# A change to a kernel

A Trainium2 kernel in raw Bass. Each change is traced through the code before it is run; then its result is given, and at the end why.

## The inputs

From the reference program:

~~~python
D_MODEL = 2048
BATCH = 1
SEQ = 256
DEPTH = 1
CHUNK = 64
MLSTM_HEADS = 8
MLSTM_WIDTH = D_MODEL
MLSTM_HEAD_DIM = MLSTM_WIDTH // MLSTM_HEADS
QK_CONV_WIDTH = 4
POOL_GROUPS = 4
POOL_WIDTH = D_MODEL // 2
POOL_GROUP_DIM = POOL_WIDTH // POOL_GROUPS
POOL_WINDOWS = (2, 4, 8, 16)
RMS_EPS = 1e-6
IN_SPLITS = (MLSTM_WIDTH, MLSTM_WIDTH, MLSTM_WIDTH, MLSTM_WIDTH, MLSTM_WIDTH,
             MLSTM_HEADS, MLSTM_HEADS, POOL_WIDTH, POOL_WIDTH, D_MODEL, D_MODEL)
IN_WIDTH = 5 * MLSTM_WIDTH + 2 * MLSTM_HEADS + 2 * POOL_WIDTH + 2 * D_MODEL
N_META = 16
D_MIX = D_MODEL
Q_BLOCK = 128
ROPE_THETA = 10000.0
A_HEADS = 8
A_QK_DIM = 64
A_V_DIM = 2 * A_QK_DIM
A_WIDTH = A_HEADS * A_V_DIM
B_HEADS = 8
B_Q_LORA = 512
B_KV_LORA = 256
B_NOPE = 128
B_ROPE = 64
B_V_DIM = 128
B_WIDTH = B_HEADS * B_V_DIM
A_Q_COLS = A_HEADS * 2 * A_QK_DIM
A_K_COLS = A_HEADS * 2 * A_QK_DIM
A_V_COLS = A_WIDTH
A_G_COLS = A_WIDTH
B_CQ_COLS = B_Q_LORA
B_CKV_COLS = B_KV_LORA
def setup_inputs(seed=0):
    out = dict(first_inputs(seed))
    for name, value in second_inputs(seed + 1).items():
        if name != "x":
            out[name + "_2"] = value
    return out
def setup_inputs(seed=0):
    import zlib
    import numpy as np
    out = dict(_drawn_inputs(seed))
    spreads = {}
    factors = {'mlstm_i_bias': 64.0,
     'qk_conv_b': 8.0,
     'mlstm_norm_w': 2.725,
     'attn_norm_w_2': 6.274,
     'diff_lambda_2': 2.871,
     'diff_subln_w_2': 32.357,
     'mla_q_norm_w_2': 8.0,
     'mla_kv_norm_w_2': 8.0,
     'final_norm_w_2': 8.195}
    for name, (base, spread) in spreads.items():
        noise = np.random.default_rng([zlib.crc32(name.encode()), seed]).standard_normal(out[name].shape)
        drawn = base * np.exp(spread * noise) if base else spread * noise
        out[name] = jnp.asarray(drawn.astype(out[name].dtype))
    for name, factor in factors.items():
        out[name] = (out[name] * factor).astype(out[name].dtype)
    return out
~~~

## The kernel

This version passes the check below. Parts that the changes do not touch are left out, as marked.

~~~python
import math
import numpy as np
import concourse.bass as bass
from concourse import mybir
F32 = mybir.dt.float32
F32R = mybir.dt.float32r
ACT = mybir.ActivationFunctionType
ALU = mybir.AluOpType
AX = mybir.AxisListType
P = 128
D = 2048
S = 256
META = 16
L2 = S + META
KC = D // P
TOK = S // P
H = 8
HD = D // H
VW = HD + 1
EPS = 1e-6
LAM0 = 0.8 - 0.6 * math.exp(-0.3 * 0)
MLA_SCALE = (128 + 64) ** -0.5
COLS = 512
SLOT_KC = 2
SLOT = SLOT_KC * COLS
RING = 4
LEAD = 3
# ... lines 28 to 67 left out
LAYOUTS = slot_layouts()
# ... lines 69 to 81 left out
SMALL, SMALL_W = packed((
# ... lines 83 to 86 left out
CONST, CONST_W = packed((
    ("ones", 128), ("dmask", 384), ("inv", 64), ("rel", KEYS),
    ("slope", 8), ("cos", L2), ("sin", L2), ("rot", 128)))
def build_program(nc, ctx, x, meta, w_stream, w_gates, pool_w, small_in, const_in, post_w, final_w, out):
    x1_dram = nc.dram_tensor("x1_kept", (P, TOK, D), F32, kind="Internal").ap()
    BASE = 16512
    R_X, R_C, R_Y, R_Z, R_V, R_T = 51200, 86016, 118784, 151552, 167936, 184384
    KB4 = 4096
    def sb(name, shape, dt, offset):
        return nc.alloc_sbuf_tensor_at(name, shape, dt, offset=BASE + offset)
# ... lines 97 to 102 left out
    xh = sb("xh", [P, KC, S], F32R, R_X)
    xl = sb("xl", [P, KC, S], F32R, R_X + 16384)
# ... lines 105 to 129 left out
    work = [sb(f"work{b}", [P, 4, S], F32, R_T + b * 4352) for b in range(4)]
# ... lines 131 to 135 left out
    cqn = sb("cqn", [P, TOK, COLS], F32, R_T)
    sqs = sb("sqs", [P, COLS], F32, R_T + 4352)
    sqk = sb("sqk", [P, 2, L2], F32, R_T + 4352)
    diagk = sb("diagk", [P, L2], F32, R_T + 2 * 4352)
    stat = sb("stat", [P, 144], F32, T4)
    x2h = sb("x2h", [P, KC, L2], F32R, R_X)
    x2l = sb("x2l", [P, KC, L2], F32R, R_X + 17408)
    metan = sb("metan", [META, D], F32, R_V)
    metasq = sb("metasq", [META, D], F32, R_T)
    metat = sb("metat", [P, KC, META], F32, R_V + 8192)
    aq = sb("aq", [P, H, S], F32, R_C)
    ak = sb("ak", [P, H, L2], F32, R_C + 8192)
    kn = sb("kn", [P, H, L2], F32, R_C + 16896)
# ... lines 149 to 154 left out
    qn = sb("qn", [P, H, S], F32, R_Y + 24576)
    ckvf = sb("ckvf", [P, 3, L2], F32, R_Z)
    avt = sb("avt", [P, H, L2], F32, R_Z + 4608)
    gates = sb("gates", [P, KC, S], F32, R_Z)
# ... lines 159 to 174 left out
    yn = sb("yn", [P, TOK, D], F32, R_C)
    finalw = sb("finalw", [P, D], F32, R_C + 16384)
    x1r = sb("x1r", [P, TOK, D], F32, R_Y)
    ps = nc.alloc_psum_tensor("ps", [P, 8, 512], F32)
    def sm(name, a=0, n=None):
        lo, hi = SMALL[name]
        return small[:, lo + a:lo + a + (n or hi - lo - a)]
    def cn(name, a=0, n=None, p=P):
# ... lines 183 to 192 stand in the diff
        if name not in sems:
            sems[name] = ctx.enter_context(nc.semaphore(name))
        return sems[name]
    raw_in = [sem(f"raw_in{r}") for r in range(RING)]
    wh_done = sem("wh_done")
    split_done = sem("split_done")
    slots_done = sem("slots_done")
    s_tile = sem("first_tile_summed")
    psum_free = [sem("psum_free0"), sem("psum_free1")]
# ... lines 202 to 210 left out
    FIRST_G = group_numbers()
    def pe_group(pe, n, frees, out_at, moving, tiles, tokens, ring=0, kcs=KC, cols=COLS, before=None,
                 chunk=lambda kc: kc, first_tile_early=False, like=None):
        hi, lo = moving
# ... lines 215 to 217 left out
        for k, turn_of in steps:
# ... lines 219 to 230 left out
            for c in range(SLOT_KC):
# ... lines 232 to 241 left out
                else:
                    two = tokens.stop - tokens.start <= S
                    for j in range(cols // P):
                        f = slice(j * P, (j + 1) * P)
                        st = a and (j % 2 == 0 or not two)
                        free(c, j)
                        pe.matmul(out_at(j), whr[:, c, f], hi[:, kc, tokens], start=st, stop=False,
                                  skip_group_check=True)
                        pe.matmul(out_at(j), whr[:, c, f], lo[:, kc, tokens], start=False, stop=False,
                                  skip_group_check=True)
                        last = pe.matmul(out_at(j), wlr[:, c, f], hi[:, kc, tokens], start=False, stop=z,
                                         skip_group_check=True)
            if not tiles or turn_of[-1] == len(tiles) - 1:
                last.then_inc(slots_done, 1)
            elif k == kcs // SLOT_KC - 1:
                last.then_inc(s_tile, 1)
    def half_bank(parity):
        return lambda j: ps[:, 2 * parity + j // 2, (j % 2) * S:(j % 2) * S + S]
    def whole_bank(first, width=COLS):
        return lambda m: ps[:, first + m, 0:width]
    def banks(parity):
        return ps[:, 2 * parity:2 * parity + 2, :].rearrange("p b (j s) -> p (b j) s", j=2)
    s_x, s_small, s_const, s_wg = [sem("x_in0"), sem("x_in1")], sem("small_in"), sem("const_in"), sem("wg_in")
    s_x_squares, s_x_mean, s_rstd, s_x_normed = sem("x_squares"), sem("x_mean"), sem("x_rstd"), sem("x_normed")
    s_x_turned, s_x_high, s_x_low = sem("x_turned"), sem("x_high"), sem("x_low")
# ... lines 267 to 278 left out
    s_ga, s_gb, s_merged = sem("ga_sigmoid"), sem("gb_sigmoid"), sem("merged")
    s_out_squares, s_post, s_x_again = sem("out_squares"), sem("post_w_in"), sem("x_again")
    s_out_mean, s_out_rstd, s_x1 = sem("out_mean"), sem("out_rstd"), sem("x1_done")
    s_out = sem("stored")
# ... lines 283 to 291 stand in the diff
    s_cqs, s_cqm, s_cqr, s_cqn, s_cqt, s_cql = (sem("cq_squares"), sem("cq_mean"), sem("cq_rstd"),
                                                sem("cq_normed"), sem("cq_turned"), sem("cq_low"))
    s_avt, s_avm, s_avn = sem("av_kept"), sem("av_turned"), sem("av_done")
    s_qpr, s_qpm, s_qp, s_l1, s_l2, s_lam = (sem("qp_raw"), sem("qp_rotated"), sem("qp_done"), sem("lambda_sums"), sem("lambda_exp"),
                                                   sem("lambda_done"))
    s_gsum, s_gs, s_gate = sem("gate_summed"), sem("gate_sigmoid"), sem("gate_done")
    pair = {name: sem("pair_" + name) for name in (
        "queries", "scores_d", "scores_m", "max_d", "exp_d", "mix", "max_m", "exp_m", "turned_d", "kept_d",
        "sums_d", "squares", "mean", "rstd", "scale", "normed_d", "back_d", "out_d", "turned_m", "kept_m",
# ... lines 301 to 307 left out
    def _(sp):
# ... lines 309 to 315 left out
        with sp.Fori(1, SLOTS // RING) as i:
            for r in range(RING):
                sp.wait_ge(split_done, i * RING + (r - RING + 1))
                sp.dma_start(raw[r][:, :, :], w_stream[bass.ds(i * RING + r, 1), :, :, :].rearrange(
                    "o p c n -> p (o c) n")).then_inc(raw_in[r], 16)
        for n in range(SLOTS - SLOTS % RING, SLOTS):
            sp.wait_ge(split_done, n - RING + 1)
            sp.dma_start(raw[n % RING][:, :, :], w_stream[n]).then_inc(raw_in[n % RING], 16)
# ... lines 324 to 328 left out
        sp.wait_ge(s_xkept, 16)
        sp.wait_ge(s_out, 4 * 16)
    @block.tensor
# ... lines 332 to 340 stand in the diff
                if m == TOK - 1:
                    last.then_inc(s, 1)
        last_block = [(m, 3) for m in range(TOK)]
        by_feature(xn, s_x_normed, s_x_turned, [(m, b) for m in range(TOK) for b in range(3)])
        def groups(name, i, moving, token_kinds=(), before=None):
            kinds = dict((a, b) for a, b, _ in STAGES)[name]
# ... lines 347 to 350 left out
            for j, kind in enumerate(kinds):
                by_token = kind in token_kinds
                pe_group(pe, FIRST[name] + i * per + off,
                         [(psum_free[j % 2], FIRST_G[name] // 2 + i * (len(kinds) // 2) + j // 2, 0)],
                         whole_bank(2 * (j % 2)) if by_token else half_bank(j % 2), moving[kind],
                         [slice(m * P, (m + 1) * P) for m in range(TOK)] if by_token else None, slice(0, S),
                         kcs=slots_of(kind) * SLOT_KC, like=FIRST[name] + one * per + off,
                         first_tile_early=name == "WO" and not in_loop and (i, j) == (1, 1), before=before and (lambda k, j=j, kind=kind: before(j, kind, k)))
                off += slots_of(kind)
        X, Y, Z = (xh, xl), (yh, yl), (zh, zl)
# ... lines 361 to 367 stand in the diff
        pe.wait_ge(s_wgl, 1)
        for kc in range(KC):
            o = ps[0:GATE_W, 4, 0:S]
            pe.matmul(o, wgh[:, kc, :], xh[:, kc, :], start=kc == 0, stop=False)
            pe.matmul(o, wgl[:, kc, :], xh[:, kc, :], start=False, stop=False)
            last = pe.matmul(o, wgh[:, kc, :], xl[:, kc, :], start=False, stop=kc == KC - 1)
# ... lines 374 to 432 left out
        def merged_there(i, j, k):
            pe.wait_ge(s_merged, (k * SLOT_KC + SLOT_KC - 1) // 4 + 1)
            if i == 1 and j == 0 and k == 2:
                pe.wait_ge(s_meta_normed, 1)
                for c in range(KC):
                    last = turn(ps[:, 6, c * META:(c + 1) * META], metan[:, c * P:(c + 1) * P], META)
# ... lines 439 to 442 left out
        uses = [FIRST_G["CKQ"] // 2, FIRST_G["CKQ"] // 2]
        X2 = (x2h, x2l)
# ... lines 445 to 457 stand in the diff
            for parity in parities:
                uses[parity] += 1
        n = FIRST["CKQ"]
        pe_group(pe, n, [(psum_free[0], uses[0], 0)], whole_bank(0), X2, xtok, None, before=x2_there)
        used(0)
        pe_group(pe, n + GROUP, [(psum_free[1], uses[1], 0)], whole_bank(2, L2), X2, None, slice(0, L2), cols=384)
        used(1)
        def second(stage, j, k):
# ... lines 466 to 472 left out
            if stage == "AK" and j == 0 and k == 7:
                pe.wait_ge(s_ckd, 1)
                pe.matmul(ps[:, 6, 0:L2], cn("ones"), diagk[:, :], start=True, stop=True).then_inc(s_ckb, 1)
            if stage == "AV" and j == 0 and k == 2:
                pe.wait_ge(s_ckl, 1)
                pe.matmul(ps[:, 7, 0:L2], cn("rot"), ckvf[:, 2, :], start=True, stop=True).then_inc(s_krm, 1)
# ... lines 479 to 484 left out
            if stage == "AQ" and k == 3:
                pe.wait_ge(s_avt, j + 1)
# ... lines 487 to 646 left out
    def _(act):
        def drain():
            act.drain()
        def split(n, r, layout):
            act.wait_ge(raw_in[r], 16 * slot_turn(n, r) + 16)
            wait(act, slots_done, n - RING + 1)
            act.activation(slot_view(wh_at[r], layout), raw[r][:, :, :], ACT.Copy).then_inc(wh_done, 1)
        act.sem_inc(s_head_kept, 1)
        for m in range(TOK):
            act.wait_ge(s_x[m], 16)
# ... lines 657 to 674 stand in the diff
            act.wait_ge(s_y_summed, 2 * q + m + 1)
            act.activation(sqs[:, :], yn[:, m, q * COLS:(q + 1) * COLS], ACT.Square,
                           accum_out=stat[:, 12 + 4 * m + q:13 + 4 * m + q])
            act.drain().then_inc(s_y_squares, 1)
        def evac(kind, k, i, j, done):
            if kind == "qk":
                q = i * 2 + j
                if k == 0:
                    act.wait_ge(slots_done, done)
                    wait(act, s_qk, q)
                    for jj in range(4):
                        last = act.activation(
                            work[0][:, jj, :], banks(j)[:, jj, :], ACT.Identity,
                            bias=small[:, bass.ds(SMALL["conv_b"][0] + q * 4 + jj, 1)],
                            scale=small[:, bass.ds(SMALL["conv_w"][0] + q * 16 + 4 * jj + 3, 1)])
                    last.then_inc(s_conv_first, 1)
                if k == 3:
                    act.wait_ge(s_conv, q + 1)
                    act.activation(work[1][:, :, :], work[0][:, :, :], ACT.Sigmoid).then_inc(s_conv_sigmoid, 1)
            if kind == "v" and k == 0:
                act.wait_ge(slots_done, done)
# ... lines 696 to 700 left out
                last.then_inc(psum_free[j], 1)
            if kind == "o" and k == 0:
                act.wait_ge(slots_done, done)
# ... lines 704 to 706 left out
                act.activation(work[0][:, :, :], banks(0), ACT.Sigmoid).then_inc(psum_free[0], 1)
            if kind == "z" and k == 0:
                act.wait_ge(slots_done, done)
                act.activation(work[1][:, :, :], banks(1), ACT.Sigmoid).then_inc(s_z_sigmoid, 1)
            if kind == "u" and k == 0:
                act.wait_ge(slots_done, done)
                wait(act, s_pool, i)
                act.wait_ge(s_pad, 1)
                act.activation(upad[:, :, META:META + S], banks(0), ACT.Copy).then_inc(s_u_kept, 1)
                act.drain().then_inc(psum_free[0], 1)
            if kind == "zb" and k == 0:
                act.wait_ge(slots_done, done)
                act.wait_ge(s_y, 4)
                wait(act, s_yb_done, i)
                act.activation(work[1][:, :, :], banks(1), ACT.Sigmoid).then_inc(s_zb_sigmoid, 1)
            if kind == "ga" and k == 0:
                act.wait_ge(slots_done, done)
                wait(act, s_merged, i)
                if isinstance(i, int):
                    act.wait_ge(s_yb_done, 2)
                act.activation(work[0][:, :, :], banks(0), ACT.Sigmoid).then_inc(s_ga, 1)
                act.drain().then_inc(psum_free[0], 1)
            if kind == "gb" and k == 0:
                act.wait_ge(slots_done, done)
                act.activation(work[1][:, :, :], banks(0), ACT.Sigmoid).then_inc(s_gb, 1)
                act.drain().then_inc(psum_free[0], 1)
            if kind == "wo" and k == 0:
                act.wait_ge(slots_done, done)
                act.wait_ge(s_merged, 4)
                for m in range(TOK):
                    out_squares(i * 2 + j, m)
# ... lines 738 to 766 stand in the diff
                act.drain().then_inc(psum_free[0], 1)
                act.sem_inc(s_qpr, 1)
            if kind == "uv" and k == 0:
                act.wait_ge(slots_done, done)
                c = slice((j - 2) * COLS, (j - 1) * COLS)
                act.activation(vbn[:, 0:2, c], ps[:, 0:2, :], ACT.Copy)
                act.drain().then_inc(psum_free[0], 1)
                act.activation(vbn[0:META, 2, c], ps[0:META, 2, :], ACT.Copy)
                act.drain().then_inc(psum_free[1], 1)
            if kind == "g" and k == (1 if isinstance(i, int) and i == 3 else 3):
                act.wait_ge(s_gsum, i + 1)
                wait(act, s_gate, i)
                act.activation(work[0][:, :, :], gates[:, bass.ds(i * 4, 4), :], ACT.Sigmoid).then_inc(s_gs, 1)
# ... lines 780 to 786 left out
        def quarter(p, k, odd, late):
# ... lines 788 to 795 left out
            if k == 0:
                if first >= 1 and not late:
                    act.wait_ge(pair["scale"], p)
                    for m in range(TOK):
                        act.activation(ond[:, m, :], ps[:, 7, m * P:(m + 1) * P], ACT.Copy,
                                       scale=stat[:, b1 + 24 + m:b1 + 25 + m])
# ... lines 802 to 804 left out
                    for m in range(TOK):
                        act.activation(onm[:, m, :], ps[:, 6, m * P:(m + 1) * P], ACT.Copy,
                                       scale=stat[:, b1 + 32 + m:b1 + 33 + m])
# ... lines 808 to 821 left out
            if k == 3 and here and not late:
# ... lines 823 to 825 left out
                for m in range(TOK):
                    act.activation(ond[:, m, :], ps[:, 7, m * P:(m + 1) * P], ACT.Square,
                                   scale=stat[:, b + 12 + 2 * m:b + 13 + 2 * m],
                                   accum_out=stat[:, b + 18 + m:b + 19 + m])
# ... lines 830 to 835 stand in the diff
                act.activation(metasq[:, :], metan[:, :], ACT.Square, accum_out=stat[0:META, 24:25])
                act.drain().then_inc(s_meta_squares, 1)
            if kind == "ak" and j == 0 and k == 3:
# ... lines 839 to 844 left out
            if kind == "qk" and isinstance(i, int) and j == 0 and k == 4:
                act.wait_ge(s_wg, 16)
                act.activation(wgh[:, :, :], wg[:, :, :], ACT.Copy).then_inc(s_wgh, 1)
# ... lines 848 to 855 left out
            if kind == "v" and i == 1 and j == 0 and k == 5:
                act.wait_ge(s_gate_scanned, 1)
                act.activation(rows[:, 2, :], rows[:, 2, :], ACT.Exp, scale=-1.0).then_inc(s_gate_bound, 1)
            if kind in ("o", "z"):
# ... lines 860 to 863 left out
                if k == 4:
                    act.wait_ge(s_head_denominator, h + 1)
                    for m in range(TOK):
                        last = act.activation(ps[:, 5, m * S:m * S + S], ps[:, 6 + m, 0:HD], ACT.Square,
                                              scale=stat[:, 2 + m:3 + m], accum_out=stat[:, 4 + m:5 + m])
                    act.drain().then_inc(s_head_squares, 1)
                if k == 7:
                    act.wait_ge(s_head_turned, h + 1)
# ... lines 872 to 901 stand in the diff
            if kind == "w2" and i == 0 and j == 0 and k < 2:
                quarter(H, k, 0, True)
            if kind == "g" and isinstance(i, int) and i == 3 or kind == "w2" and i == 0 and j == 0:
                for turn, b in enumerate(OUT_ORDER):
                    if (kind, k) == HIGH_AT[turn]:
                        act.wait_ge(s_out_gated, turn + 1)
                        act.activation(oh[:, 4 * b:4 * b + 4, :], gates[:, 4 * b:4 * b + 4, :], ACT.Copy).then_inc(
                            s_out_high, 1)
        run(act, split, evac, attend, attend_late, {"CKQ": between})
# ... lines 911 to 913 left out
    def _(dve):
        tt, ts, stt = dve.tensor_tensor, dve.tensor_scalar, dve.scalar_tensor_tensor
        def drain():
            dve.drain()
        def split(n, r, layout):
            dve.wait_ge(wh_done, n + 1)
            tt(slot_view(wl_at[r], layout), raw[r][:, :, :], slot_view(wh_at[r], layout).bitcast(F32),
               ALU.subtract).then_inc(split_done, 1)
        for m in range(TOK):
            dve.wait_ge(s_x_squares, m + 1)
            ts(stat[:, m:m + 1], stat[:, m:m + 1], 1.0 / D, EPS, ALU.mult, ALU.add).then_inc(s_x_mean, 1)
            dve.wait_ge(s_rstd, m + 1)
# ... lines 926 to 940 stand in the diff
            dve.tensor_copy(hi, src)
            drain()
            tt(lo, src, hi.bitcast(F32), ALU.subtract).then_inc(s, 1)
        def y_sum(q, m):
            c = slice(q * COLS, (q + 1) * COLS)
            tt(yn[:, m, c], ps[:, 2 * (1 - q % 2) + m, :], x1r[:, m, c], ALU.add).then_inc(s_y_summed, 1)
        def evac(kind, k, i, j, done):
            if kind == "qk":
                q = i * 2 + j
                if k < 3:
# ... lines 951 to 957 left out
                    if k == 2:
                        last.then_inc(psum_free[j], 1)
# ... lines 960 to 962 left out
                if k == 4:
                    dve.wait_ge(s_conv_sigmoid, q + 1)
                    tt(qk[:, bass.ds(q * 4, 4), :], work[0][:, :, :], work[1][:, :, :], ALU.mult).then_inc(s_qk, 1)
            if kind == "z":
                t = work[2]
                if k == 1:
                    dve.wait_ge(s_z_sigmoid, i + 1)
                    tt(t[:, :, :], banks(1), work[1][:, :, :], ALU.mult).then_inc(psum_free[1], 1)
# ... lines 971 to 984 left out
            if kind == "u":
# ... lines 986 to 998 left out
                if k == 3:
# ... lines 1000 to 1006 left out
                    tt(pooled[:, :, 0:16], work[3][:, :, 0:16], u[:, :, META:META + 16], ALU.subtract).then_inc(
                        s_pool, 1)
                    drain()
            if kind == "zb":
                t = work[2]
                if k == 1:
                    dve.wait_ge(s_zb_sigmoid, i + 1)
                    tt(t[:, :, :], banks(1), work[1][:, :, :], ALU.mult).then_inc(psum_free[1], 1)
# ... lines 1015 to 1024 left out
            if kind == "pa" and k == 0:
                dve.wait_ge(slots_done, done)
                dve.wait_ge(s_ga, i + 1)
                tt(work[2][:, :, :], banks(1), work[0][:, :, :], ALU.mult).then_inc(psum_free[1], 1)
            if kind == "pb":
                if k == 0:
                    dve.wait_ge(slots_done, done)
                    dve.wait_ge(s_gb, i + 1)
                    tt(work[3][:, :, :], banks(1), work[1][:, :, :], ALU.mult).then_inc(psum_free[1], 1)
                    drain()
                if k == 1:
                    tt(work[2][:, :, :], work[2][:, :, :], work[3][:, :, :], ALU.add)
                    drain()
                if k == 2:
                    split_high_low(mh[:, bass.ds(i * 4, 4), :], ml[:, bass.ds(i * 4, 4), :], work[2][:, :, :], s_merged)
                    drain()
            if kind == "wo" and k == 1:
                q = i * 2 + j
                dve.wait_ge(s_out_squares, q + 1)
                dve.wait_ge(s_post, 16)
                c = slice(q * COLS, (q + 1) * COLS)
# ... lines 1046 to 1062 stand in the diff
                tt(g, g, work[0][:, :, :], ALU.mult).then_inc(s_gate, 1)
                drain()
            if kind == "w2" and k == 0:
                dve.wait_ge(slots_done, done)
# ... lines 1067 to 1069 left out
        def quarter(p, k, odd, late):
# ... lines 1071 to 1074 left out
            if k == 0 and not late:
                if first >= 1:
                    dve.wait_ge(pair["rstd"], p)
                    tt(stat[:, b1 + 24:b1 + 26], stat[:, b1 + 12:b1 + 16].rearrange("p (t c) -> p t c", c=2)[:, :, 0],
                       stat[:, b1 + 22:b1 + 24], ALU.mult).then_inc(pair["scale"], 1)
                if here:
# ... lines 1081 to 1088 left out
                    ts(stat[:, b + 4:b + 8], stat[:, b:b + 4], -0.125, None, ALU.mult).then_inc(pair["max_d"], 1)
# ... lines 1090 to 1109 left out
            if k == 1 and late:
                if here:
# ... lines 1112 to 1115 left out
                    for t, (lo, w) in enumerate(segs):
                        dve.tensor_reduce(stat[:, b + 26 + t:b + 27 + t], pm[odd][:, lo:lo + w], AX.X, ALU.max)
                    drain()
                    ts(stat[:, b + 28:b + 30], stat[:, b + 26:b + 28], -MLA_SCALE, None, ALU.mult).then_inc(
                        pair["max_m"], 1)
            if k == 3 and here and not late:
                dve.wait_ge(pair["exp_m"], p + 1)
                dve.reciprocal(stat[:, b + 32:b + 34], stat[:, b + 30:b + 32]).then_inc(pair["inverse_m"], 1)
                dve.wait_ge(pair["squares"], p + 1)
# ... lines 1125 to 1130 stand in the diff
                    ts(stat[0:META, 24:25], stat[0:META, 24:25], 1.0 / D, EPS, ALU.mult, ALU.add).then_inc(s_meta_mean, 1)
                if i == 1 and k == 0:
                    dve.wait_ge(s_meta_rstd, 1)
                    ts(metan[:, :], metan[:, :], stat[0:META, 25:26], None, ALU.mult).then_inc(s_meta_normed, 1)
                if i == 1 and k == 5:
# ... lines 1136 to 1141 stand in the diff
                tt(lt, lp[:, :, 0, :], lp[:, :, 1, :], ALU.mult)
                drain()
                dve.tensor_reduce(stat[:, 40:42], lt, AX.X, ALU.add).then_inc(s_l1, 1)
            if kind == "ak" and j == 0 and k == 7:
                dve.wait_ge(s_l2, 1)
                tt(stat[:, 42:43], stat[:, 41:42], stat[:, 40:41], ALU.subtract)
                drain()
                ts(stat[:, 42:43], stat[:, 42:43], -LAM0, None, ALU.add).then_inc(s_lam, 1)
            if kind == "ak" and j == 0 and k == 3:
                dve.wait_ge(s_cksum, 1)
                ts(stat[:, 30:33], ps[:, 5, 0:3], 1.0 / S, EPS, ALU.mult, ALU.add).then_inc(s_ckm, 1)
# ... lines 1153 to 1172 left out
            if kind == "av" and j == 0 and k == 5:
# ... lines 1174 to 1178 left out
                tt(kpe[:, :], kpe[:, :], f, ALU.add).then_inc(s_kpe, 1)
# ... lines 1180 to 1186 left out
            if kind == "aq" and k == 5:
                dve.wait_ge(s_avm, j + 1)
                if j == 0:
                    dve.wait_ge(s_xkept, 16)
# ... lines 1191 to 1194 left out
            if kind == "uk" and j == 1 and k == 0:
# ... lines 1196 to 1201 left out
                tt(qp[:, :, :], qp[:, :, :], work[2][:, :, :], ALU.add).then_inc(s_qp, 1)
# ... lines 1203 to 1212 left out
            if kind == "qk" and isinstance(i, int) and j == 0 and k == 5:
                dve.wait_ge(s_wgh, 1)
                tt(wgl[:, :, :], wg[:, :, :], wgh[:, :, :].bitcast(F32), ALU.subtract).then_inc(s_wgl, 1)
# ... lines 1216 to 1241 left out
            if kind in ("o", "z"):
# ... lines 1243 to 1264 left out
                if k == 5:
                    dve.wait_ge(s_head_squares, h + 1)
                    ts(stat[:, 6:8], stat[:, 4:6], 1.0 / HD, EPS, ALU.mult, ALU.add).then_inc(s_head_mean, 1)
                if k == 6:
# ... lines 1269 to 1271 left out
                    for m in range(TOK):
                        ts(hn[:, m, :], ps[:, 6 + m, 0:HD], stat[:, 10 + m:11 + m], None, ALU.mult)
                    dve.drain().then_inc(s_head_normed, 1)
        def row_mean(m, s):
# ... lines 1276 to 1281 stand in the diff
                dve.wait_ge(s_out_squares, 4 + m)
                row_mean(m, s_out_mean)
                tt(on[:, m, c3], ps[:, 2 + m, :], postw[:, c3], ALU.mult)
                if m == 1:
# ... lines 1286 to 1320 stand in the diff
            if kind == "w2" and i == 0 and j == 0 and k < 2:
                quarter(H, k, 0, True)
            if kind == "g" and isinstance(i, int) and i == 3 or kind == "w2" and i == 0 and j == 0:
                for turn, b in enumerate(OUT_ORDER):
                    c = slice(4 * b, 4 * b + 4)
                    if (kind, k) == HIGH_AT[turn]:
                        drain()
                        tt(gates[:, c, :], gates[:, c, :], oall[:, c, :], ALU.mult).then_inc(s_out_gated, 1)
        run(dve, split, evac, attend, attend_late, {"CKQ": between})
        for m in range(TOK):
            if m == 0:
                dve.wait_ge(s_tile, 2)
            else:
                dve.wait_ge(slots_done, SLOTS)
# ... lines 1335 to 1343 left out
    def _(pool):
        pool.memset(vn[:, :, :].rearrange("p m (h d) -> p m h d", h=H)[:, :, :, HD:VW], 1.0).then_inc(s_one, 1)
        half = sm("half", 0, 2)
        pool.wait_ge(s_small, 16)
        for m in range(TOK):
            pool.wait_ge(s_x_mean, m + 1)
            pool.tensor_tensor(stat[:, 2 + m:3 + m], stat[:, m:m + 1], half[:, 0:1], ALU.pow).then_inc(s_rstd, 1)
        def set_down(h):
            e = small[0:H, bass.ds(SMALL["ident"][0] + h, 1)]
            pool.tensor_tensor(mrow[:, :], rows[:, 0, :], e.to_broadcast([H, S]), ALU.mult).then_inc(s_head_keys, 1)
            pool.tensor_copy(kst[:, :, :], qk[:, bass.ds(h * 2 + KC, 2), :]).then_inc(s_head_keys, 1)
        def rstd(h):
            pool.wait_ge(s_head_mean, h + 1)
            pool.tensor_tensor(stat[:, 8:10], stat[:, 6:8], half, ALU.pow).then_inc(s_head_rstd, 1)
# ... lines 1358 to 1363 left out
            set_down(h + 1)
            rstd(h)
        pool.wait_ge(s_head_scores, H)
# ... lines 1367 to 1386 stand in the diff
        pool.wait_ge(s_ckm, 1)
        pool.tensor_tensor(stat[:, 33:36], stat[:, 30:33], const3, ALU.pow).then_inc(s_ckr, 1)
        def set_queries(p):
            pool.tensor_copy(qst[1][:, :], qn[:, bass.ds(p, 1), :].rearrange("p o s -> p (o s)")).then_inc(
                pair["queries"], 1)
            pool.drain()
            for b in range(2):
                r = slice(64 * b, 64 * b + 64)
                pool.tensor_copy(qhalf[b][r, :], aq[r, bass.ds(p, 1), :].rearrange("p o s -> p (o s)")).then_inc(
                    pair["queries"], 1)
            pool.drain()
        def set_rotated(t):
            pool.tensor_copy(qst[2][:, :], qp[:, bass.ds(t, 1), :].rearrange("p o s -> p (o s)")).then_inc(
                pair["queries"], 1)
        def pair_rstd(p, odd):
            b = 64 + 40 * odd
            pool.wait_ge(pair["mean"], p + 1)
            pool.tensor_tensor(stat[:, b + 22:b + 24], stat[:, b + 20:b + 22], half, ALU.pow).then_inc(pair["rstd"], 1)
# ... lines 1405 to 1428 left out
        for m in range(TOK):
            pool.wait_ge(s_y_mean, m + 1)
            pool.tensor_tensor(stat[:, 22 + m:23 + m], stat[:, 20 + m:21 + m], half[:, 0:1], ALU.pow).then_inc(s_y_rstd, 1)
def small_array(v):
    a = np.zeros((P, SMALL_W), np.float32)
    def put(name, m):
        lo, hi = SMALL[name]
# ... lines 1436 to 1456 left out
def const_array():
    a = np.zeros((P, CONST_W), np.float32)
    def put(name, m):
        lo, hi = CONST[name]
# ... lines 1461 to 1473 left out
    half = 32
# ... lines 1475 to 1485 left out
def stream_array(v):
# ... lines 1487 to 1495 left out
    aq, ak, av, ag = (groups(w2[:, i * 1024:(i + 1) * 1024]) for i in range(4))
    cq, bg = groups(w2[:, 4096:4608]), groups(w2[:, 4928:5952])
    kr = w2[:, 4864:4928]
    ckv = groups(np.concatenate([w2[:, 4608:4864], kr, kr, np.zeros((D, 128), w2.dtype)], 1))
    uq = v["w_uq_2"].reshape(512, H, 192)
    uqn, uqr = groups(uq[:, :, :P].reshape(512, 1024)), groups(uq[:, :, P:].reshape(512, 512))
    ukv = v["w_ukv_2"].reshape(256, H, 2, P)
    uk, uv = groups(ukv[:, :, 0].reshape(256, 1024)), groups(ukv[:, :, 1].reshape(256, 1024))
# ... lines 1504 to 1538 left out
~~~

## The check

Each version is built for the chip and then run in the instruction-level simulator with its race detector on. The run must end, and the outputs must be finite and agree with the reference within bounds. A version can fail by a data race, a semaphore race, a deadlock, NaN or inf, wrong values, a read of memory that it has not written, or a refusal by the build. The simulator fills memory that was never written with NaN and refuses most reads of bytes that still belong to an earlier tile.

## Change 1, to the kernel above

~~~diff
--- before.py
+++ after.py
@@ -183,10 +183,13 @@
         lo, hi = CONST[name]
         return const[0:p, lo + a:lo + a + (n or hi - lo - a)]
     ident = sm("ident")
+    r1row = cn("dmask", 0, L2)
+    def r1_over(n, a=0):
+        return r1row[:, a:L2].unsqueeze(1).to_broadcast([P, n, L2 - a])
     def spread(ap, n):
         return ap.unsqueeze(2).to_broadcast([ap.shape[0], ap.shape[1], n])
     on = sb("on", [P, TOK, D], F32, R_Z)
-    postw = sb("postw", [P, D], F32, R_X)
+    postw = sb("postw", [P, D], F32, R_T + 2 * 4352)
     xr = sb("xr", [P, TOK, D], F32, R_Y)
     sems = {}
     def sem(name):
@@ -283,9 +286,10 @@
     s_meta, s_meta_squares, s_meta_mean, s_meta_rstd, s_meta_normed, s_meta_turned, s_meta_kept = (sem("meta_in"), sem("meta_squares"), sem("meta_mean"),
                                                       sem("meta_rstd"), sem("meta_normed"), sem("meta_turned"),
                                                       sem("meta_kept"))
-    s_xkept, s_x1_squares, s_x1_mean, s_x1_rstd, s_x1_normed, s_x2_turned, s_x2_high, s_x2_low = (
-        sem("x1_kept"), sem("x1_squares"), sem("x1_mean"), sem("x1_rstd"), sem("x1_normed"), sem("x2_turned"),
+    s_xkept, s_x1_squares, s_x1_mean, s_x1_rstd, s_x2_turned, s_x2_high, s_x2_low = (
+        sem("x1_kept"), sem("x1_squares"), sem("x1_mean"), sem("x1_rstd"), sem("x2_turned"),
         sem("x2_high"), sem("x2_low"))
+    s_r1_diagonal, s_r1_spread, s_ckv_kept = sem("r1_diagonal"), sem("r1_spread"), sem("ckv_kept")
     s_cks, s_cksum, s_ckm, s_ckr, s_ckd, s_ckb, s_krm, s_ckl, s_kpe = (
         sem("ckv_squares"), sem("ckv_sums"), sem("ckv_mean"), sem("ckv_rstd"), sem("ckv_diagonal"),
         sem("ckv_spread"), sem("kr_rotated"), sem("ckv_low"), sem("kpe_done"))
@@ -332,9 +336,9 @@
     def _(pe):
         def turn(o, i, n=P):
             return pe.transpose(o, i, ident[0:n, 0:n])
-        def by_feature(rows_, made, s, parts):
+        def by_feature(rows_, made, s, parts, pieces=2):
             for m, b in parts:
-                pe.wait_ge(made, 2 * m + b // 2 + 1)
+                pe.wait_ge(made, pieces * m + b * pieces // 4 + 1)
                 for c in range(4 * b, 4 * b + 4):
                     last = turn(ps[:, c // 2, (c % 2) * S + m * P:(c % 2) * S + (m + 1) * P],
                                 rows_[:, m, c * P:(c + 1) * P])
@@ -361,7 +365,7 @@
         def x_there(j, kind, k):
             if j == 0 and k == 1:
                 by_feature(xn, s_x_normed, s_x_turned, last_block)
-            pe.wait_ge(s_x_low, (k * SLOT_KC + SLOT_KC - 1) // 4 + 1)
+            pe.wait_ge(s_x_low, k + 1)
         groups("QK", 0, {"qk": X}, before=x_there)
         with pe.Fori(1, 4) as i:
             groups("QK", i, {"qk": X})
@@ -445,13 +449,17 @@
         xtok = [slice(META, META + P), slice(META + P, L2)]
         pe.wait_ge(psum_free[0], uses[0])
         pe.wait_ge(s_meta_kept, 1)
-        by_feature(on, s_x1_normed, s_x2_turned, [(0, 0)])
-        pe.wait_ge(psum_free[1], uses[1])
-        by_feature(on, s_x1_normed, s_x2_turned, [(m, b) for b in range(3) for m in range(TOK)][1:])
+        by_feature(xr, s_x1, s_x2_turned, [(0, 0), (0, 2), (0, 3), (1, 0)], 4)
         def x2_there(k):
             if k == 1:
-                by_feature(on, s_x1_normed, s_x2_turned, last_block)
-            pe.wait_ge(s_x2_low, (k * SLOT_KC + SLOT_KC - 1) // 4 + 1)
+                pe.wait_ge(psum_free[1], uses[1])
+                by_feature(xr, s_x1, s_x2_turned, [(0, 1), (1, 1), (1, 2)], 4)
+            if k == 2:
+                by_feature(xr, s_x1, s_x2_turned, [(1, 3)], 4)
+            if k == 7:
+                pe.wait_ge(s_r1_diagonal, 1)
+                pe.matmul(ps[:, 7, 0:S], cn("ones"), diagk[:, 0:S], start=True, stop=True).then_inc(s_r1_spread, 1)
+            pe.wait_ge(s_x2_low, k + 1)
         def both():
             return [(psum_free[0], uses[0], 0), (psum_free[1], uses[1], 2)]
         def used(*parities):
@@ -657,18 +665,18 @@
             act.activation(xsq[:, m, :], xn[:, m, :], ACT.Square, accum_out=stat[:, m:m + 1]).then_inc(s_x_squares, 1)
         split(0, 0, LAYOUTS[0])
         def high_parts(hi, b, name, s):
-            for j in range(4):
-                c = 4 * b + j
-                last = act.activation(hi[:, c, :], ps[:, c // 2, (c % 2) * S:(c % 2) * S + S], ACT.Copy,
-                                      scale=sm(name, c, 1))
-            last.then_inc(s, 1)
+            for p in range(2 * b, 2 * b + 2):
+                for c in (2 * p, 2 * p + 1):
+                    last = act.activation(hi[:, c, :], ps[:, c // 2, (c % 2) * S:(c % 2) * S + S], ACT.Copy,
+                                          scale=sm(name, c, 1))
+                last.then_inc(s, 1)
         for b in range(4):
             act.wait_ge(s_x_turned, b + 1)
             high_parts(xh, b, "norm_pre", s_x_high)
             if b + 1 < LEAD:
                 split(b + 1, b + 1, LAYOUTS[b + 1])
         def out_squares(q, m):
-            act.activation(ps[:, 4 + m, :], ps[:, 2 * (q % 2) + m, :], ACT.Square,
+            act.activation(work[1][:, 0:2, :].rearrange("p a s -> p (a s)"), ps[:, 2 * (q % 2) + m, :], ACT.Square,
                            accum_out=stat[:, 12 + 4 * m + q:13 + 4 * m + q])
             act.drain()
         def y_squares(q, m):
@@ -738,29 +746,26 @@
                 act.drain().then_inc(s_out_squares, 1)
             if kind == "ckv" and k == 0:
                 act.wait_ge(slots_done, done)
-                act.activation(ckvf[:, :, :], ps[:, 2:5, 0:L2], ACT.Copy)
-                act.drain().then_inc(psum_free[1], 1)
+                act.wait_ge(s_ckv_kept, 1)
                 act.activation(sqk[:, :, :], ckvf[:, 0:2, :], ACT.Square).then_inc(s_cks, 1)
             if kind == "cq" and k == 0:
                 act.wait_ge(slots_done, done)
-                act.activation(cqn[:, :, :], ps[:, 0:2, :], ACT.Copy)
+                act.wait_ge(s_x1_rstd, 1)
+                for m in range(TOK):
+                    act.activation(cqn[:, m, :], ps[:, m, :], ACT.Copy, scale=stat[:, 28 + m:29 + m])
                 act.drain().then_inc(psum_free[0], 1)
                 for m in range(TOK):
                     act.activation(sqs[:, :], cqn[:, m, :], ACT.Square, accum_out=stat[:, 36 + m:37 + m])
                     drain()
                 act.drain().then_inc(s_cqs, 1)
-            if kind in ("ak", "av", "uk") and k == 0:
+            if kind == "uk" and k == 0:
                 act.wait_ge(slots_done, done)
-                to = {"ak": ak, "av": avt, "uk": kn}[kind]
                 for b in range(2):
-                    act.activation(to[:, 4 * j + 2 * b:4 * j + 2 * b + 2, :], ps[:, 2 * b:2 * b + 2, 0:L2], ACT.Copy)
+                    act.activation(kn[:, 4 * j + 2 * b:4 * j + 2 * b + 2, :], ps[:, 2 * b:2 * b + 2, 0:L2], ACT.Copy)
                     act.drain().then_inc(psum_free[b], 1)
-                if kind == "av":
-                    act.sem_inc(s_avt, 1)
-            if kind in ("aq", "uq") and k == 0:
+            if kind == "uq" and k == 0:
                 act.wait_ge(slots_done, done)
-                to = aq if kind == "aq" else qn
-                act.activation(to[:, 4 * j:4 * j + 4, :], banks(j), ACT.Copy).then_inc(psum_free[j], 1)
+                act.activation(qn[:, 4 * j:4 * j + 4, :], banks(j), ACT.Copy).then_inc(psum_free[j], 1)
             if kind == "ur" and k == 0:
                 act.wait_ge(slots_done, done)
                 act.activation(work[1][:, :, :], banks(0), ACT.Copy)
@@ -830,6 +835,11 @@
                 act.drain().then_inc(pair["squares"], 1)
                 keep(pair["kept_m"], pair["turned_m"])
         def attend(kind, k, i, j):
+            if kind == "cq" and k in (1, 2):
+                x2_high_parts(k + 1)
+            if kind == "cq" and k == 3:
+                x1_squares(2)
+                x1_squares(3)
             if kind == "wo" and i == 0 and j == 0 and k == 4:
                 act.wait_ge(s_meta, 16)
                 act.wait_ge(s_merged, 4)
@@ -872,30 +882,29 @@
                     wait(act, s_y, i)
                     act.activation(work[3][:, 2 * j:2 * j + 2, :],
                                    ps[:, 4, :].rearrange("p (a s) -> p a s", a=2), ACT.Copy).then_inc(s_head_kept, 1)
+        def x1_squares(c):
+            m, q = c // 2, slice(c % 2 * 1024, c % 2 * 1024 + 1024)
+            act.wait_ge(s_x1, 2 * c + 2)
+            act.activation(work[0][:, :, :].rearrange("p a s -> p (a s)"), xr[:, m, q], ACT.Square,
+                           scale=D ** -0.5, accum_out=stat[:, 44 + c:45 + c])
+            act.drain().then_inc(s_x1_squares, 1)
+        def x2_high_parts(b):
+            act.wait_ge(s_x2_turned, b + 1)
+            high_parts(x2h[:, :, META:L2], b, "attn_norm", s_x2_high)
         def between():
-            def x1_squares(c):
-                m, q = c // 2, slice(c % 2 * 1024, c % 2 * 1024 + 1024)
-                act.wait_ge(s_x1, c + 1)
-                act.activation(work[0][:, :, :].rearrange("p a s -> p (a s)"), xr[:, m, q], ACT.Square,
-                               scale=D ** -0.5, accum_out=stat[:, 44 + c:45 + c])
-                act.drain().then_inc(s_x1_squares, 1)
             n = FIRST["CKQ"]
             act.wait_ge(s_tile, 1)
             out_squares(3, 0)
             act.drain().then_inc(s_out_squares, 1)
-            x1_squares(0)
-            x1_squares(1)
+            for t in range(LEAD):
+                split(n + t, (n + t) % RING, LAYOUTS[n + t])
             act.wait_ge(slots_done, n)
             out_squares(3, 1)
             act.drain().then_inc(s_out_squares, 1)
-            split(n, n % RING, LAYOUTS[n])
-            split(n + 1, (n + 1) % RING, LAYOUTS[n + 1])
-            x1_squares(2)
-            x1_squares(3)
-            split(n + 2, (n + 2) % RING, LAYOUTS[n + 2])
-            for b in range(4):
-                act.wait_ge(s_x2_turned, b + 1)
-                high_parts(x2h[:, :, META:L2], b, "attn_norm", s_x2_high)
+            x2_high_parts(0)
+            x1_squares(0)
+            x1_squares(1)
+            x2_high_parts(1)
         def attend_late(kind, k, i, j):
             if kind == "g":
                 quarter(i * 2 + k // 4, k % 4, k // 4, True)
@@ -926,15 +935,15 @@
             for q in (slice(0, D // 2), slice(D // 2, D)):
                 ts(xn[:, m, q], xn[:, m, q], stat[:, 2 + m:3 + m], None, ALU.mult).then_inc(s_x_normed, 1)
         split(0, 0, LAYOUTS[0])
-        def low_parts(lo, hi, b, name, s):
-            for j in range(4):
-                c = 4 * b + j
-                last = stt(out=lo[:, c, :], in0=ps[:, c // 2, (c % 2) * S:(c % 2) * S + S], scalar=sm(name, c, 1),
-                           in1=hi[:, c, :].bitcast(F32), op0=ALU.mult, op1=ALU.subtract)
-            last.then_inc(s, 1)
+        def low_parts(lo, hi, b, name, s_high, s):
+            for p in range(2 * b, 2 * b + 2):
+                dve.wait_ge(s_high, p + 1)
+                for c in (2 * p, 2 * p + 1):
+                    last = stt(out=lo[:, c, :], in0=ps[:, c // 2, (c % 2) * S:(c % 2) * S + S], scalar=sm(name, c, 1),
+                               in1=hi[:, c, :].bitcast(F32), op0=ALU.mult, op1=ALU.subtract)
+                last.then_inc(s, 1)
         for b in range(4):
-            dve.wait_ge(s_x_high, b + 1)
-            low_parts(xl, xh, b, "norm_pre", s_x_low)
+            low_parts(xl, xh, b, "norm_pre", s_x_high, s_x_low)
             if b + 1 < LEAD:
                 split(b + 1, b + 1, LAYOUTS[b + 1])
         def split_high_low(hi, lo, src, s):
@@ -1046,17 +1055,32 @@
                 tt(on[:, :, c], ps[:, 2 * j:2 * j + 2, :],
                    postw[:, c].unsqueeze(1).to_broadcast([P, TOK, COLS]), ALU.mult).then_inc(psum_free[j], 1)
             if kind == "cq":
-                if k == 2:
+                if k == 3:
                     dve.wait_ge(s_cqs, 1)
                     ts(stat[:, 36:38], stat[:, 36:38], 1.0 / COLS, EPS, ALU.mult, ALU.add).then_inc(s_cqm, 1)
-                if k == 4:
+                if k == 5:
                     dve.wait_ge(s_cqr, 1)
                     for m in range(TOK):
                         ts(cqn[:, m, :], cqn[:, m, :], stat[:, 38 + m:39 + m], None, ALU.mult)
                     dve.drain().then_inc(s_cqn, 1)
+            if kind == "ckv" and k == 0:
+                dve.wait_ge(slots_done, done)
+                tt(ckvf[:, :, :], ps[:, 2:5, 0:L2], r1_over(3), ALU.mult).then_inc(psum_free[1], 1)
+                dve.drain().then_inc(s_ckv_kept, 1)
+            if kind in ("ak", "av") and k == 0:
+                dve.wait_ge(slots_done, done)
+                to = ak if kind == "ak" else avt
+                for b in range(2):
+                    tt(to[:, 4 * j + 2 * b:4 * j + 2 * b + 2, :], ps[:, 2 * b:2 * b + 2, 0:L2], r1_over(2),
+                       ALU.mult).then_inc(psum_free[b], 1)
+                if kind == "av":
+                    dve.drain().then_inc(s_avt, 1)
+            if kind == "aq" and k == 0:
+                dve.wait_ge(slots_done, done)
+                tt(aq[:, 4 * j:4 * j + 4, :], banks(j), r1_over(4, META), ALU.mult).then_inc(psum_free[j], 1)
             if kind == "g" and k == 0:
                 dve.wait_ge(slots_done, done)
-                dve.tensor_copy(gates[:, bass.ds(i * 4, 4), :], banks(0)).then_inc(s_gsum, 1)
+                tt(gates[:, bass.ds(i * 4, 4), :], banks(0), r1_over(4, META), ALU.mult).then_inc(s_gsum, 1)
             if kind == "g" and k == (2 if isinstance(i, int) and i == 3 else 4):
                 dve.wait_ge(s_gs, i + 1)
                 g = gates[:, bass.ds(i * 4, 4), :]
@@ -1125,6 +1149,24 @@
                 ts(stat[:, b + 20:b + 22], stat[:, b + 18:b + 20], 1.0 / P, EPS, ALU.mult, ALU.add).then_inc(
                     pair["mean"], 1)
         def attend(kind, k, i, j):
+            if kind == "cq" and k in (1, 2):
+                x2_low_parts(k + 1)
+            if kind == "cq" and k == 4:
+                dve.wait_ge(s_x1_squares, 4)
+                for m in range(TOK):
+                    ts(stat[:, 26 + m:27 + m], stat[:, 44 + 2 * m:45 + 2 * m], stat[:, 45 + 2 * m:46 + 2 * m], EPS,
+                       ALU.add, ALU.add)
+                dve.drain().then_inc(s_x1_mean, 1)
+            if kind == "cq" and k == 6:
+                dve.wait_ge(s_x1_rstd, 1)
+                for m in range(TOK):
+                    ts(diagk[:, m * P:(m + 1) * P], ident, stat[:, 28 + m:29 + m], None, ALU.mult)
+                dve.drain().then_inc(s_r1_diagonal, 1)
+                dve.memset(r1row[:, 0:META], 1.0)
+            if kind == "ckv" and k == 1:
+                dve.wait_ge(s_r1_spread, 1)
+                dve.tensor_copy(r1row[:, META:L2], ps[:, 7, 0:S])
+                drain()
             if kind == "wo" and j == 0:
                 if i == 0 and k == 6:
                     dve.wait_ge(s_meta_squares, 1)
@@ -1136,6 +1178,10 @@
                     dve.wait_ge(s_meta_turned, 1)
                     tt(metat[:, :, :], ps[:, 6, 0:S].rearrange("p (c s) -> p c s", c=KC), spread(sm("attn_norm"), META),
                        ALU.mult).then_inc(s_meta_kept, 1)
+                    drain()
+                    dve.tensor_copy(x2h[:, :, 0:META], metat[:, :, :])
+                    drain()
+                    tt(x2l[:, :, 0:META], metat[:, :, :], x2h[:, :, 0:META].bitcast(F32), ALU.subtract)
             if kind == "ak" and j == 0 and k == 1:
                 lp = sm("lambda").rearrange("p (a b d) -> p a b d", a=2, b=2)
                 lt = work[3][:, 3, 0:128].rearrange("p (a d) -> p a d", a=2)
@@ -1276,6 +1322,8 @@
             dve.tensor_reduce(stat[:, 20 + m:21 + m], stat[:, 12 + 4 * m:16 + 4 * m], AX.X, ALU.add)
             drain()
             ts(stat[:, 20 + m:21 + m], stat[:, 20 + m:21 + m], 1.0 / D, EPS, ALU.mult, ALU.add).then_inc(s, 1)
+        def x2_low_parts(b):
+            low_parts(x2l[:, :, META:L2], x2h[:, :, META:L2], b, "attn_norm", s_x2_high, s_x2_low)
         def between():
             c3 = slice(3 * COLS, D)
             def mean(m):
@@ -1286,35 +1334,24 @@
                     dve.drain().then_inc(psum_free[1], 1)
                 else:
                     drain()
-            def x1_rows(m):
+            def x1_rows(m, pieces):
                 dve.wait_ge(s_out_rstd, m + 1)
-                for q in (slice(0, D // 2), slice(D // 2, D)):
-                    stt(out=xr[:, m, q], in0=on[:, m, q], scalar=stat[:, 22 + m:23 + m], in1=xr[:, m, q],
+                for q in pieces:
+                    c = slice(q * COLS, (q + 1) * COLS)
+                    stt(out=xr[:, m, c], in0=on[:, m, c], scalar=stat[:, 22 + m:23 + m], in1=xr[:, m, c],
                         op0=ALU.mult, op1=ALU.add).then_inc(s_x1, 1)
-            def x1_scale(m):
-                dve.wait_ge(s_x1_squares, 2 * m + 2)
-                ts(stat[:, 26 + m:27 + m], stat[:, 44 + 2 * m:45 + 2 * m], stat[:, 45 + 2 * m:46 + 2 * m], EPS,
-                   ALU.add, ALU.add).then_inc(s_x1_mean, 1)
-                dve.wait_ge(s_x1_rstd, m + 1)
-                for q in (slice(0, D // 2), slice(D // 2, D)):
-                    ts(on[:, m, q], xr[:, m, q], stat[:, 28 + m:29 + m], None, ALU.mult).then_inc(s_x1_normed, 1)
             n = FIRST["CKQ"]
             dve.wait_ge(s_x_again, 16)
             mean(0)
-            x1_rows(0)
+            x1_rows(0, range(4))
+            split(n, n % RING, LAYOUTS[n])
             mean(1)
-            x1_scale(0)
-            x1_rows(1)
-            split(n, n % RING, LAYOUTS[n])
-            x1_scale(1)
-            split(n + 1, (n + 1) % RING, LAYOUTS[n + 1])
-            split(n + 2, (n + 2) % RING, LAYOUTS[n + 2])
-            dve.tensor_copy(x2h[:, :, 0:META], metat[:, :, :])
-            drain()
-            tt(x2l[:, :, 0:META], metat[:, :, :], x2h[:, :, 0:META].bitcast(F32), ALU.subtract)
-            for b in range(4):
-                dve.wait_ge(s_x2_high, b + 1)
-                low_parts(x2l[:, :, META:L2], x2h[:, :, META:L2], b, "attn_norm", s_x2_low)
+            x1_rows(1, range(3))
+            x2_low_parts(0)
+            x1_rows(1, [3])
+            for t in range(1, LEAD):
+                split(n + t, (n + t) % RING, LAYOUTS[n + t])
+            x2_low_parts(1)
         def attend_late(kind, k, i, j):
             if kind == "g":
                 quarter(i * 2 + k // 4, k % 4, k // 4, True)
@@ -1367,20 +1404,20 @@
         pool.memset(upad[:, :, 0:META], 0.0).then_inc(s_pad, 1)
         pool.dma_start(poolw[:, :, :], pool_w).then_inc(s_pool_w_in, 16)
         rstd(H - 1)
+        pool.dma_start(metan[:, :], meta).then_inc(s_meta, 16)
         pool.wait_ge(slots_done, FIRST["WO"])
+        pool.wait_ge(s_merged, 4)
         pool.dma_start(postw[:, :], post_w).then_inc(s_post, 16)
         pool.dma_start(xr[:, :, :], x.rearrange("(m p) d -> p m d", p=P)).then_inc(s_x_again, 16)
-        pool.dma_start(metan[:, :], meta).then_inc(s_meta, 16)
         pool.wait_ge(s_meta_mean, 1)
         pool.tensor_tensor(stat[0:META, 25:26], stat[0:META, 24:25], sm("half", 0, 1)[0:META, :], ALU.pow).then_inc(s_meta_rstd, 1)
         for m in range(TOK):
             pool.wait_ge(s_out_mean, m + 1)
             pool.tensor_tensor(stat[:, 22 + m:23 + m], stat[:, 20 + m:21 + m], half[:, 0:1], ALU.pow).then_inc(s_out_rstd, 1)
-        for m in range(TOK):
-            pool.wait_ge(s_x1_mean, m + 1)
-            pool.tensor_tensor(stat[:, 28 + m:29 + m], stat[:, 26 + m:27 + m], half[:, 0:1], ALU.pow).then_inc(s_x1_rstd, 1)
-        pool.wait_ge(s_x1, 4)
+        pool.wait_ge(s_x1, 8)
         pool.dma_start(x1_dram, xr[:, :, :]).then_inc(s_xkept, 16)
+        pool.wait_ge(s_x1_mean, 1)
+        pool.tensor_tensor(stat[:, 28:30], stat[:, 26:28], half, ALU.pow).then_inc(s_x1_rstd, 1)
         const3 = sm("half", 0, 3)
         pool.wait_ge(s_cqm, 1)
         pool.tensor_tensor(stat[:, 38:40], stat[:, 36:38], half, ALU.pow).then_inc(s_cqr, 1)
~~~

### Trace

1. The diff, in order.
- `r1row` aliases the first 272 columns of `dmask` in `const`. `postw` moves to `R_T + 8704`. `s_x1_normed` goes; `s_r1_diagonal`, `s_r1_spread` and `s_ckv_kept` come.
- `by_feature` gains `pieces`. `x_there` now waits `s_x_low >= k + 1`.
- PE before CKQ: transposes come from `xr` under `s_x1`, partly inside `x2_there`. A spread matmul goes into bank 7 at k == 7, and the wait is `s_x2_low >= k + 1`.
- ACT: `high_parts` increments per chunk pair. `out_squares` writes `work[1]` instead of banks 4 and 5. `cq` is scaled on evacuation; ak, av, aq and ckv leave ACT. `between` is reordered.
- DVE: `low_parts` increments per pair and waits `s_high` itself. Evacuations multiply by `r1_over`. The x1 rows come in 512-column pieces; the meta columns of `x2h`/`x2l` are made earlier.
- Pool: the `metan` load moves up, `postw` and `xr` wait `s_merged >= 4`, and one `stat[:, 28:30]` power replaces two.

2. `postw` space. It is 2048 × 4 = 8192 bytes, R_T+8704 to R_T+16896. `work[2]` starts at 8704, and `work[3]` ends at 13056+4096 = 17152. Do loads meet live `work` data? Their printed last readers are DVE's `pb` k == 1 and k == 2, before the fourth `s_merged` increment. `pool.wait_ge(s_merged, 4)` closes it. `diagk` also lies there; DVE writes it at cq k == 6, after its own `mean(1)` read of `postw`.

3. `by_feature` counts. With pieces = 2, `b * 2 // 4` equals `b // 2`, as before. With pieces = 4 the wait is 4m + b + 1; (1,3) needs 8. `x1_rows` gives 4, then 3, then 1, total 8, in that order.

4. Pair counts for the first input. `high_parts` for b covers p = 2b and 2b+1, chunks 2p and 2p+1. Over four blocks `s_x_high` and `s_x_low` reach 8. PE at slot k reads kc = 2k and 2k+1, that is pair k. `s_x_low >= k + 1` therefore covers the operands `hi[:, kc]` and `lo[:, kc]` for k = 0, 3 and 7.

5. Does the wait also cover what PE overwrites? The transposes sit at `ps[:, c // 2, (c % 2) * S + ...]`: chunks 0,1 in bank 0, chunks 2,3 in bank 1, up to 14,15 in bank 7. Group 0 of QK writes `half_bank(0)`: j = 0,1 in bank 0 and j = 2,3 in bank 1. Both banks are written already at k = 0, c = 0, since j runs over all four.
- Old wait at k = 0: (0+1)//4+1 = 1, which meant block 0, chunks 0 to 3. Banks 0 and 1 had both been read.
- New wait at k = 0: `s_x_low >= 1`, which means only pair 0, chunks 0 and 1. Only bank 0 has been read.

6. Does anything else hold PE back from bank 1? `free(c, j)` takes its data from `(psum_free[j % 2], FIRST_G[name] // 2 + ..., 0)`. For the first group the count is the group number, and the printed increments of `psum_free[0]` are evacuations that follow a group, so they cannot stand for the pair-1 reads. The body of `free` is left out, but none of its arguments names `s_x_low` or `s_x_high`. The split of slot 0 stands before the loop on DVE (`split(0, 0, LAYOUTS[0])`), so it is finished before pair 0 and orders nothing after it. DVE's next work is pair 1: `dve.wait_ge(s_high, 2)`, then `stt` reads of `ps[:, 1, 0:256]` and `ps[:, 1, 256:512]`.

7. Run by hand: DVE finishes pair 0, `s_x_low` = 1. PE passes `x_there(k=0)` and issues three matmuls each for j = 0 and j = 1, then j = 2 with `start=st` true into `ps[:, 1, 0:256]`. These are the very bytes of chunk 2. Meanwhile DVE reads chunk 2 and chunk 3, and ACT's high part of pair 1 may still be reading as well, since `s_x_low` = 1 says nothing of it. No semaphore joins these reads to that write. The Trainium skill's PSUM page says two engines on one bank and quadrant at once raise a collision and give colliding readers wrong data; here even the addresses coincide.

8. The same question for CKQ. `whole_bank(0)` puts m = 0 in bank 0 and m = 1 in bank 1. `x2_there(0)` waits `s_x2_low >= 1`, pair 0 alone. DVE's `x2_low_parts(0)` still has pair 1 to read from bank 1, and `psum_free[0]` was consumed before the transposes. The step order for tiles is left out, but if tile 1 starts at k = 0, the same unordered overlap recurs.

9. Deadlock in the moved transposes? `attend` must run alongside the group under way: the passing code makes `s_meta_normed` in `wo` i == 1, k == 0, which PE needs at k == 2 of that group. So cq k = 1 serves pairs 4,5 and k = 2 serves pairs 6,7, after PE's transposes at k = 1 and 2, each issued before its low wait. The chain squares (k = 3), mean (k = 4), pool power, diagonal (k = 6), spread at PE k = 7 has no cycle.

10. Does the spread matmul hit chunks 14,15 in bank 7, being issued before `s_x2_low >= 8`? `s_r1_diagonal` is incremented by a DVE drain after `x2_low_parts(3)` on the same queue, and those low parts waited for ACT's high parts. That orders it.

11. Scaling. `dve.memset(r1row[:, 0:META], 1.0)` and the spread fill all 272 columns before ckv's evacuation. The meta columns are already normalised, so 1.0 is right. cq is scaled per row by `stat[:, 28 + m]` after `s_x1_rstd`. Later `dmask` readers, if any, are in left-out lines. The `metan` load follows `rstd(H - 1)`, whose `s_head_mean` wait comes after the last head's products; other tenants of R_V there are not printed.

12. Removed scratch in banks 4 and 5: `out_squares` now writes `work[1]`, last read by DVE in `pb` k == 0 before `s_merged` 4, for which ACT waits. Its `metasq` overlap is on ACT itself, with drains.

13. Weighing. The arithmetic and the waits for operands look sound, and no cycle shows. The finer `s_x_low` wait forgets that slot 0 already writes bank 1. That is met at the first QK group, unordered on every schedule, and appears again at CKQ. The forecast is a data race in PSUM between PE's writes and DVE's or ACT's reads of bank 1.

Verdict before the run: it fails with a data race (chance of passing: 12 in 100).

### Result

The version failed with a data race.

~~~text
PsumBankConflict: PSUM bank conflict (core 0): PE WRITE(ps) and the earlier Activation READ(ps) both use PSUM bank 1, partitions 0-31, and nothing orders them: the earlier instruction is Activation instruction #7 and engine PE is only synchronized with Activation instructions through #5.
Prior Instruction I-7464 : ACT Activation out=[dt.float32r@xh_61_set+768:[[4096, 128], [1, 256]]] in=[dt.float32@ps_set+768:[[4096, 128], [1, 256]], 0, dt.float32@small_92_set+3:[[613, 128], [1, 1]], 0] func=ActivationFunctionType.Copy  update:S[x_high]++1
Current Instruction I-250 :  PE Matmult out=[dt.float32@ps_set+512:[[4096, 128], [1, 256]]] in=[dt.float32r@xh_61_set:[[4096, 128], [1, 256]], dt.float32r@wh0_53_set+304:[[1088, 128], [1, 128]]] start_tensor_calc=True stop_tensor_calc=False tile_size=(128, 128) tile_position=(0, 0) 
~~~

## Trying a fix

Steps 5 to 7 found it. PE's write at ps+512, start of bank 1, meets Activation #7's read of chunk 3 at ps+768; PE is synchronized only through #5. Slot 0 needs both pairs 0 and 1 read. Step 8's CKQ wait likely has the same slip.

~~~diff
--- before.py
+++ after.py
@@ -366,5 +366,5 @@
             if j == 0 and k == 1:
                 by_feature(xn, s_x_normed, s_x_turned, last_block)
-            pe.wait_ge(s_x_low, k + 1)
+            pe.wait_ge(s_x_low, max(k + 1, 2))
         groups("QK", 0, {"qk": X}, before=x_there)
         with pe.Fori(1, 4) as i:
@@ -460,5 +460,5 @@
                 pe.wait_ge(s_r1_diagonal, 1)
                 pe.matmul(ps[:, 7, 0:S], cn("ones"), diagk[:, 0:S], start=True, stop=True).then_inc(s_r1_spread, 1)
-            pe.wait_ge(s_x2_low, k + 1)
+            pe.wait_ge(s_x2_low, max(k + 1, 2))
         def both():
             return [(psum_free[0], uses[0], 0), (psum_free[1], uses[1], 2)]
~~~

Count 2 means DVE has read pair 1, after ACT's reads of it through `s_high`, so banks 0 and 1 are free before slot 0. Pairs 0 and 1 come from block 0, transposed before either group, so no cycle arises; later slots keep their counts. What remains is a second fault hidden behind the early stop: the moved `metan` load or the reused `dmask` columns, whose neighbours are not printed. Passing is more likely than not. Chance of passing: 76 in 100.

The patched version passed the check.

The run confirms that a count of two before slot 0 closes the reported race and that nothing it hid fails the check; the patched version was not run on a chip. This cures the fault. It gives up the start of slot 0 after pair 0 alone; the per-pair waits from slot 1 on stay. The CKQ hunk rests on a guess at the left-out step order, and no run tested it alone.

## Why change 1 failed

The deciding rule is one bank and quadrant for one engine at a time, as the Trainium skill's PSUM page has it. In the passing kernel `(k * SLOT_KC + SLOT_KC - 1) // 4 + 1` gave 1 at k = 0 as well, but one count stood for all four chunks of block 0, so both banks had been read. On a chip the accesses could collide, or PE could overwrite chunk 2 before DVE reads it.

The trace in hindsight. The verdict was right. Steps 5 to 7 decided it and hold. Step 7 named ACT's read of pair 1 as well as DVE's; the message reports ACT's.

Step 8's CKQ overlap depends on the left-out step order, a condition that step 13 drops when it says the overlap appears again at CKQ. It was not reached in the failing version; the patched version waits there too, so its run does not show whether that wait was needed.

Steps 2 and 12 closed as sound, and step 11 found the scaling sound; the patched version, which keeps those lines, ran without a fault there. It also keeps the transpose lists and the spread matmul of steps 9 and 10, so its run bears those out under the raised count at k = 0. Step 11 left open the later readers of `dmask` and the other tenants of R_V, and step 9 leaned on an inference about when `attend` runs.

To carry over. When a wait on consumed PSUM data is made finer, check which banks and quadrants each released step writes as well as which operands it reads; a count that covers the operands may leave readers of a bank that the step writes unfinished.
